# A change to a kernel

A Trainium2 kernel in raw Bass. Each change is traced through the code before it is run; then its result is given, and at the end why.

## The inputs

From the reference program:

~~~python
D_MODEL = 1024
BATCH = 1
SEQ = 256
DEPTH = 2
N_MIXERS = 2
N_POOL_LAYERS = (DEPTH + 1) // 2
N_MLA_LAYERS = DEPTH // 2
POOL_WINDOWS = (2, 4, 8, 16)
N_POOL_GROUPS = len(POOL_WINDOWS)
POOL_GROUP = D_MODEL // N_POOL_GROUPS
N_HEADS = D_MODEL // 128
QK_NOPE_DIM = 128
QK_ROPE_DIM = 64
V_HEAD_DIM = 128
Q_LORA_RANK = 3 * D_MODEL // 8
KV_LORA_RANK = D_MODEL // 8
QK_HEAD_DIM = QK_NOPE_DIM + QK_ROPE_DIM
ROPE_THETA = 10000.0
Q_BLOCK = 128
D_FF = ((8 * D_MODEL // 3 + 255) // 256) * 256
RMS_EPS = 1e-6
DEPTH_2 = 1
MEM_LEN = 256
NSA_HEADS = 8
NSA_KV_HEADS = 2
NSA_HEAD_DIM = 64
NSA_REP = NSA_HEADS // NSA_KV_HEADS
CMP_BLOCK = 32
CMP_STRIDE = 16
SEL_BLOCK = 64
N_SELECT = 16
WINDOW = 512
NSA_WIDTH = NSA_HEADS * NSA_HEAD_DIM
KV_WIDTH = NSA_KV_HEADS * NSA_HEAD_DIM
GMLP_WIDTH = 256
GMLP_GROUPS = 4
GMLP_CHUNK = 128
CONV_WIDTH = 256
CONV_TAPS = 31
MIX_WIDTH = NSA_WIDTH + GMLP_WIDTH + CONV_WIDTH
IN_WIDTH = sum(IN_SPLITS)
XATTN_HEADS = 4
D_FF_2 = 2816
def setup_inputs(seed=0):
    out = dict(first_inputs(seed))
    for name, value in second_inputs(seed + 1).items():
        if name != "x":
            out[name + "_2"] = value
    return out
def setup_inputs(seed=0):
    import zlib
    import numpy as np
    out = dict(_drawn_inputs(seed))
    spreads = {}
    factors = {'norm_mix': 2.823,
     'norm_ffn': 2.699,
     'pool_scale': 2.942,
     'mla_q_norm': 8.0,
     'mla_kv_norm': 8.0,
     'mix_norm_g_2': 3.068,
     'gmlp_ln_g_2': 8.0,
     'gmlp_ln_b_2': 8.0,
     'gmlp_bs_2': 8.0,
     'conv_dw_b_2': 3.306,
     'conv_ln_g_2': 5.937,
     'conv_ln_b_2': 7.751,
     'mix_out_g_2': 3.68,
     'xattn_norm_g_2': 8.0,
     'mem_norm_g_2': 8.0,
     'ffn_norm_g_2': 4.936,
     'ffn_dw_b_2': 5.005,
     'final_norm_g_2': 2.894}
    for name, (base, spread) in spreads.items():
        noise = np.random.default_rng([zlib.crc32(name.encode()), seed]).standard_normal(out[name].shape)
        drawn = base * np.exp(spread * noise) if base else spread * noise
        out[name] = __import__('jax').numpy.asarray(drawn.astype(out[name].dtype))
    for name, factor in factors.items():
        out[name] = (out[name] * factor).astype(out[name].dtype)
    return out
~~~

## The kernel

This version passes the check below. Parts that the changes do not touch are left out, as marked.

~~~python
from contextlib import ExitStack
import numpy as np
import concourse.bass as bass
from concourse import mybir
F32 = mybir.dt.float32
F32R = mybir.dt.float32r
I32 = mybir.dt.int32
ACT = mybir.ActivationFunctionType
ALU = mybir.AluOpType
AX = mybir.AxisListType
P = 128
SEQ = 256
NT = SEQ // P
# ... lines 14 to 47 left out
TAPS = 31
# ... lines 49 to 56 left out
POOL_TAPS = 18
VECTOR_TAPS = [(k, 0) for k in range(TAPS)] + [(k, 1) for k in range(POOL_TAPS, TAPS)]
# ... lines 59 to 64 left out
C_CDW = 78
# ... lines 66 to 107 left out
def weight_blocks(w):
# ... lines 109 to 161 left out
    cols("z_u", win, zg, GW)
# ... lines 163 to 172 left out
def build(nc, w, consts, bands, out):
    blocks = weight_blocks(w)
    names = [b[0] for b in blocks]
    at = {name: names.index(name) for name in names}
# ... lines 177 to 180 left out
    out_dram = out.rearrange("b (t p) d -> p (b t) d", p=P)
    def gate_up(layer):
        if layer < 2:
            return (w["ffn_w_gate"][layer], w["ffn_w_up"][layer])
        return (w["ffn_w_up_2"][0][:, 0:FF], w["ffn_w_up_2"][0][:, FF:2 * FF])
    def down_rows(layer):
        return w["ffn_w_down"][layer] if layer < 2 else w["ffn_w_down_2"][0]
    with ExitStack() as ctx:
        def sb(name, shape, dt=F32):
            return ctx.enter_context(nc.sbuf_tensor(name, shape, dt))
        def sem(name):
            return ctx.enter_context(nc.semaphore(name))
        raw = [sb(f"raw{s}", [P, 2048]) for s in range(3)]
        wh = [sb(f"wh{s}", [P, 2048], F32R) for s in range(3)]
        wl = [sb(f"wl{s}", [P, 2048], F32R) for s in range(3)]
        xt = sb("x_tok", [P, NT, D])
        xhl = sb("xhl", [P, 2, KD, SEQ], F32R)
        xh, xl = xhl[:, 0, :, :], xhl[:, 1, :, :]
        mh = sb("mh", [P, KD, SEQ], F32R)
        ml = sb("ml", [P, KD, SEQ], F32R)
        km = sb("k_mem", [P, KD, SEQ])
        vm = sb("v_mem", [P, NT, D])
        ksw = sb("ksw", [P, GROUPS, 2, SEQ])
        s2 = [sb(f"s2_{g}", [P, HALF]) for g in range(GROUPS)]
        identr = sb("identr", [P, P], F32R)
        maskr = sb("maskr", [P, P], F32R)
        con = sb("con", [P, NCONST])
        col = sb("col", [P, NCOLS])
        gain = sb("gain", [P, D])
        junk = sb("junk", [P, HALF])
        tapped = sb("tapped", [P, SEQ])
        ss = sb("ss", [P, 16, NT, 2])
        st1 = sb("st1", [P, 16, NT])
        st2 = sb("st2", [P, 16, NT])
        rstd = sb("rstd", [P, 16, NT])
        mhalf = sb("mhalf", [P, 16])
# ... lines 217 to 223 stand in the diff
        def at_(name, shape, dt=F32, off=None):
            if off is not None:
                cursor[0] = off
            n = 4
            for d in shape[1:]:
                n *= d
            t = nc.alloc_sbuf_tensor_at(name, shape, dt, offset=base + cursor[0])
            cursor[0] += (n + 31) // 32 * 32
            assert cursor[0] <= REGION - 32, (name, cursor[0])
            return t
        memt = at_("mem_tok", [P, NT, D], off=0)
        band = at_("band", [P, NPOOL])
        bandr = at_("bandr", [P, NPOOL])
        pscale = at_("pscale", [P, D])
        prow = [at_(f"prow{i}", [P, P]) for i in range(4)]
        posi = at_("posi", [P, NT], I32)
        posf = at_("posf", [P, NT])
        ang = at_("ang", [P, NT, ROPE // 2])
        kk = at_("kk", [P, NT, ROPE // 2])
        r0 = at_("r0", [P, NT, ROPE // 2])
        r1 = at_("r1", [P, NT, ROPE // 2])
        draw = [at_(f"draw{s}", [P, D], off=(0 if s == 0 else None)) for s in range(3)]
        dh = [at_(f"dh{s}", [P, D], F32R) for s in range(3)]
        dl = [at_(f"dl{s}", [P, D], F32R) for s in range(3)]
        th = [at_(f"th{s}", [P, SEQ]) for s in range(3)]
        pr = [at_(f"pr{s}", [P, SEQ]) for s in range(3)]
        ga = at_("ga", [P, SEQ])
        cg = [at_(f"cg{s}", [P, SEQ]) for s in range(3)]
        cu = [at_(f"cu{s}", [P, SEQ]) for s in range(3)]
        gs = at_("gs", [P, SEQ])
        us = at_("us", [P, SEQ])
        hh = [at_(f"hh{s}", [P, SEQ], F32R) for s in range(3)]
        hl = [at_(f"hl{s}", [P, SEQ], F32R) for s in range(3)]
        XN = 9 * D * 4
        xn = at_("xn", [P, NT, D], off=XN)
        ds = at_("ds", [P, NT, MLA_DOWN], off=0)
        qn = at_("qn", [P, HEADS, SEQ])
        qr = at_("qr", [P, NT, HEADS * ROPE])
        qrt = at_("qrt", [P, HEADS // 2, SEQ])
        kn = at_("kn", [P, HEADS, SEQ])
        vv = at_("vv", [P, NT, HEADS * P])
        kr = at_("kr", [P, NT, 3 * ROPE])
        krt = at_("krt", [P, 2, SEQ])
        ra = at_("ra", [P, HEADS * ROPE])
        rb = at_("rb", [P, HEADS * ROPE])
        sc = [at_(f"sc{s}", [P, 3 * P]) for s in range(2)]
        pt = [at_(f"pt{s}", [P, 3 * P]) for s in range(2)]
        stat = at_("stat", [P, HEADS, 4, NT])
        mst = at_("mst", [P, 4, 2, NT])
        qt = at_("qt", [P, REP, SEQ], off=0)
        kvc = at_("kvc", [P, 2, SEQ])
        vsw = at_("vsw", [P, NT, 2 * P])
        x4 = at_("x4", [P, 2, GROUPS, SEQ])
        fl = at_("fl", [P, 2, CMP_KT, GROUPS, NCMP])
        cw1 = at_("cw1", [P, 2, CMP_KT, DH])
        cw2 = at_("cw2", [DH, 2, DH])
        hg = at_("hg", [DH, 4, 2 * GROUPS * NCMP])
        kcm = at_("kcm", [P, GROUPS, NCMP])
        hvr = at_("hvr", [DH, NSA_HEADS * NCMP])
        vbd = at_("vbd", [P, NSA_HEADS * DH])
        hc = at_("hc", [P, 2, PAD + SEQ])
        yc = at_("yc", [P, 2, SEQ])
        gate = at_("gate", [P, NT, 24])
        glf = at_("glf", [24, SEQ])
        acc2 = at_("acc2", [P, HALF])
        yn = at_("yn", [P, NT, D], off=XN)
        e1 = at_("e1", [P, HALF])
        e2 = at_("e2", [P, HALF])
        e3 = at_("e3", [P, HALF])
        wst = at_("wst", [P, GG, P])
        bsc = at_("bsc", [P, GG])
        lng = at_("lng", [P, 2, 2, GW])
# ... lines 296 to 301 stand in the diff
        ws = acc2[:, :]
        cm = [cw1[:, 0, :, :].rearrange("p k d -> p (k d)")[:, 240 * i:240 * i + 240] for i in range(4)]
        qx = at_("qx", [P, KD, SEQ], off=0)
        sx = [at_(f"sx{s}", [P, NT, SEQ]) for s in range(2)]
        px = [at_(f"px{s}", [P, NT, SEQ]) for s in range(2)]
        xst = at_("xst", [P, XHEADS, 4, NT])
        bank = [ctx.enter_context(nc.psum_tensor(f"bank{i}", [P, HALF], F32)) for i in range(8)]
        raw_full = [sem(f"raw_full{s}") for s in range(3)]
        hi_done, lo_done, block_used = sem("hi_done"), sem("lo_done"), sem("block_used")
        d_full = [sem(f"d_full{s}") for s in range(3)]
        d_hi, d_lo, down_done = sem("d_hi"), sem("d_lo"), sem("down_done")
        tanh_done, gated, prod_done = sem("tanh_done"), sem("gated"), sem("prod_done")
        gate_done, gate_sum, up_sum = sem("gate_done"), sem("gate_sum"), sem("up_sum")
        h_hi, h_ready = sem("h_hi"), sem("h_ready")
        conv_in, conv_tap = sem("conv_in"), sem("conv_tap")
        x_loaded, con_loaded, band_loaded = sem("x_loaded"), sem("con_loaded"), sem("band_loaded")
        mem_loaded, rows_loaded, pscale_loaded = sem("mem_loaded"), sem("rows_loaded"), sem("pscale_loaded")
        late_rows_loaded = sem("late_rows_loaded")
        gain_loaded, pos_loaded = sem("gain_loaded"), sem("pos_loaded")
        last_gain_loaded = sem("last_gain_loaded")
        tapped_done = sem("tapped_done")
        cols_t, cols_done, taps_halved = sem("cols_t"), sem("cols_done"), sem("taps_halved")
        pool_scaled = sem("pool_scaled")
        sq_done, rstd_done = sem("sq_done"), sem("rstd_done")
        res_done, xn_done = sem("res_done"), sem("xn_done")
        t_done, t_hi, t_lo = sem("t_done"), sem("t_hi"), sem("t_lo")
        bank_sum = sem("bank_sum")
        gained = sem("gained")
        mem_out = sem("mem_out")
        region_free = sem("region_free")
        scaled = sem("scaled")
        rope_a, rope_s = sem("rope_a"), sem("rope_s")
        ds_out, mla_sq, mla_rs, mla_scaled = sem("ds_out"), sem("mla_sq"), sem("mla_rs"), sem("mla_scaled")
        cq_t, cq_hi, cq_lo = sem("cq_t"), sem("cq_hi"), sem("cq_lo")
        kr_done, kr_t, kr_out = sem("kr_done"), sem("kr_t"), sem("kr_out")
        qk_mm, qk_out = sem("qk_mm"), sem("qk_out")
        v_mm, v_out = sem("v_mm"), sem("v_out")
# ... lines 339 to 343 left out
        z_ws, ws_loaded, ws_cut = sem("z_ws"), sem("ws_loaded"), sem("ws_cut")
        hc_done, cv_tap, cv_tap_pool = sem("hc_done"), sem("cv_tap"), sem("cv_tap_pool")
# ... lines 346 to 356 left out
        o_cmp, comp_in = sem("o_cmp"), sem("comp_in")
# ... lines 358 to 457 left out
        def _(act):
# ... lines 459 to 499 left out
            def after(name):
                hi(at[name] + 3)
# ... lines 502 to 705 left out
            def gelu_square(i):
                act.wait_ge(block_used, at[("z_v", "z_u")[i]] + 1)
                act.wait_ge(*((hc_done, 1) if i == 0 else (gz_d, 3)))
                act.activation(e1[:, :], bank[3][:, :], ACT.Square).then_inc(gz_a, 1)
            def gelu_tanh(i):
                act.wait_ge(gz_d, 3 * i + 2)
                act.activation(e1[:, :], e2[:, :], ACT.Tanh, scale=GELU_S).then_inc(gz_a, 1)
            nsa_exp(0, 0)
            act.wait_ge(block_used, at["z_vsw"] + 1)
            act.activation(vsw[:, :, :].rearrange("p a s -> p (a s)"), bank[7][:, :], ACT.Copy).then_inc(z_out, 1)
            after("z_vsw")
            nsa_exp(0, 1)
            act.wait_ge(block_used, at["z_gl"] + 1)
            act.activation(glf[:, :], bank[3][0:24, 0:SEQ], ACT.Tanh, scale=0.5).then_inc(gl_a, 1)
            after("z_gl")
            act.wait_ge(block_used, at["z_kcvc"] + 1)
            act.activation(kvc[:, :, :].rearrange("p a s -> p (a s)"), bank[2][:, :], ACT.Copy).then_inc(z_out, 1)
            nsa_pt(0, 0)
            nsa_exp(1, 0)
            after("z_kcvc")
            nsa_pt(0, 1)
            nsa_exp(1, 1)
            gelu_square(0)
            nsa_pt(1, 0)
            gelu_tanh(0)
            nsa_exp(2, 0)
            after("z_v")
            nsa_pt(1, 1)
            nsa_exp(2, 1)
            act.wait_ge(cmp_mm, 1)
            hs = bank[2][0:DH, 0:60]
            act.activation(hg[:, 0, :], hs, ACT.Square).then_inc(cmp_a, 1)
            act.wait_ge(cmp_d, 2)
            act.activation(hg[:, 1, :], hg[:, 2, :], ACT.Tanh, scale=GELU_S).then_inc(cmp_a, 1)
            nsa_pt(2, 0)
            nsa_exp(3, 0)
            gelu_square(1)
# ... lines 743 to 755 stand in the diff
                                   accum_out=lst[:, 32 + 2 * s + t:33 + 2 * s + t]).then_inc(y_sq, 1)
            nsa_pt(3, 0)
            nsa_exp(4, 0)
            nsa_pt(3, 1)
            nsa_exp(4, 1)
            act.wait_ge(cm_e, 1)
            act.activation(cm[1], cm[0], ACT.Exp, scale=NSA_SCALE).then_inc(cm_e, 1)
            nsa_pt(4, 0)
            nsa_exp(5, 0)
            act.wait_ge(gy_done, GG)
            y_squares(1, 512, 768)
            mem_block(6)
            nsa_pt(4, 1)
            nsa_exp(5, 1)
            act.wait_ge(pc_t, NT)
# ... lines 771 to 781 stand in the diff
                act.wait_ge(y_nsa, t + 1)
                act.activation(junk_for(y_sq, 5 + t, HALF), yn[:, t, 0:HALF], ACT.Square,
                               accum_out=lst[:, 32 + t:33 + t]).then_inc(y_sq, 1)
            split_t(6, xh, C_MOUT, 4, range(4), 4)
            after("mem7")
            for i in WOUT_ORDER[:3]:
                after(f"wout{i}")
            squares(7, xt, res_done, 17)
            split_t(7, xh, C_XN, 0)
            after(f"wout{WOUT_ORDER[3]}")
            def x_q(h):
                act.wait_ge(block_used, at[f"xq{h}"] + 1)
                act.activation(qx[:, 2 * h:2 * h + 2, :].rearrange("p a s -> p (a s)"), bank[QUERY_BANK[h]][:, :], ACT.Copy) \
                   .then_inc(q_out, 1)
                if h < 2:
                    after(f"xq{h}")
            def x_exp(h):
                act.wait_ge(a_max, h + 1)
                for t in range(NT):
                    act.activation(sx[h % 2][:, t, :], bank[4 + h % 2][:, t * SEQ:(t + 1) * SEQ], ACT.Exp, scale=XSCALE,
                                   bias=xst[:, h, 1, t:t + 1], accum_out=xst[:, h, 2, t:t + 1]) \
                       .then_inc(a_exp, 1)
            def x_pt(h):
                act.wait_ge(a_t, h + 1)
                if h >= 2:
                    act.wait_ge(ao_mm, h - 1)
                act.activation(px[h % 2][:, :, :].rearrange("p a s -> p (a s)"), bank[6][:, :], ACT.Copy) \
                   .then_inc(a_out, 1)
            def x_o(h):
                act.wait_ge(ao_mm, h + 1)
                act.activation(mh[:, 2 * h:2 * h + 2, :].rearrange("p a s -> p (a s)"), bank[7][:, :], ACT.Copy) \
                   .then_inc(ao_hi, 1)
            x_q(0)
            x_q(1)
            x_exp(0)
            for h in range(1, XHEADS + 1):
                if h >= 2:
# ... lines 819 to 832 left out
        def _(dve):
# ... lines 834 to 860 left out
            def residual(r, last, count):
                for t in range(NT):
                    for c in range(2):
# ... lines 864 to 868 left out
                        dve.tensor_tensor(part, bank[2 * t + c][:, :], part, ALU.add).then_inc(res_done, 1)
# ... lines 870 to 895 left out
            def ffn(layer, before):
                n0, m0 = at[f"ffn{layer}"], STEPS * layer
                def step(j, i, jj):
# ... lines 899 to 901 left out
                    if layer < 2:
                        gate, both = bank[4 + 2 * (jj % 2)], bank[5 + 2 * (jj % 2)]
                        dve.wait_ge(gate_done, m + 1)
                        dve.tensor_reduce(gs[:, :], gate[:, :].rearrange("p (a s) -> p s a", a=2), AX.X, ALU.add) \
# ... lines 906 to 910 left out
                        dve.tensor_reduce(us[:, :], both[:, :].rearrange("p (a s) -> p s a", a=2), AX.X, ALU.add) \
# ... lines 912 to 914 left out
                    else:
                        dve.wait_ge(conv_in, 2 * j + 2)
                        for half, (src, dst) in enumerate(((g, cg[s]), (u, cu[s]))):
                            for back in (1, 2):
# ... lines 919 to 921 left out
                                dve.scalar_tensor_tensor(
                                    out=dst[:, back:SEQ], in0=src[:, 0:SEQ - back],
                                    scalar=col[:, bass.ds(j + c, 1)], in1=dst[:, back:SEQ],
                                    op0=ALU.mult, op1=ALU.add).then_inc(conv_tap, 1)
# ... lines 926 to 928 left out
                    dve.scalar_tensor_tensor(out=ga[:, :], in0=th[s][:, :], scalar=1.0, in1=g,
                                             op0=ALU.add, op1=ALU.mult).then_inc(gated, 1)
# ... lines 931 to 974 left out
            def after(name):
                lo(at[name] + 3)
# ... lines 977 to 984 left out
            then(dve.tensor_scalar(kk[:, :, :], ang[:, :, :], float(1.0 / (2 * np.pi)), magic, ALU.mult, ALU.add))
            then(dve.tensor_scalar(kk[:, :, :], kk[:, :, :], -magic, None, ALU.add))
            rest = 2 * np.pi
            src = ang
            for bits in (2 ** 5, 2 ** 14, 2 ** 23, None):
                part = float(np.float32(rest)) if bits is None else float(np.floor(rest * bits) / bits)
                rest -= part
                then(dve.scalar_tensor_tensor(out=r0[:, :, :], in0=kk[:, :, :], scalar=-part, in1=src[:, :, :],
                                              op0=ALU.mult, op1=ALU.add))
# ... lines 994 to 998 left out
            dve.tensor_scalar(r1[:, :, :], r1[:, :, :], float(np.pi / 2), None, ALU.add).then_inc(rope_a, 1)
# ... lines 1000 to 1041 left out
            def rope(src, dst, nh, t):
# ... lines 1043 to 1052 left out
                return dve.tensor_tensor(dst, ra[:, 0:n], rb[:, 0:n], ALU.add)
# ... lines 1054 to 1081 left out
            def mla_max(h):
# ... lines 1083 to 1085 left out
                for t, (a, b) in enumerate(((0, P), (P, 3 * P))):
                    ins = dve.tensor_tensor_reduce(sc[h % 2][:, a:b], bank[4 + h % 2][:, a:b], mask[:, a:b], MLA_SCALE,
                                                   3.0 * NEG, ALU.add, ALU.max, stat[:, h, 0, t:t + 1])
# ... lines 1089 to 1098 left out
                dve.wait_ge(o_hi, h + 1)
                dve.tensor_tensor(xl[:, h, :], bank[7][:, (h % 2) * SEQ:(h % 2 + 1) * SEQ], xh[:, h, :].bitcast(F32),
                                  ALU.subtract).then_inc(o_lo, 1)
            for h in range(2):
                mla_max(h)
                mla_norm(h)
            for h in range(HEADS):
                if h + 2 < HEADS:
                    mla_max(h + 2)
                mla_o(h)
                if h + 2 < HEADS:
                    mla_norm(h + 2)
                if h in (2, 4, 6):
                    after(("uq2", "ukv", "wo0")[h // 2 - 1])
            after("wo1")
            after("wo2")
            residual(2, block_used, at["wo3"] + 1)
            dve.sem_inc(region_free, 1)
            norm(4, 4, C_FFN + 8)
            after("wo3")
            ffn(1, "mem3")
            residual(3, down_done, 3 + 2 * STEPS)
            dve.wait_ge(gain_loaded, 16)
            times_gain()
            dve.memset(kcm[:, :, :], 0.0).then_inc(kcm_zero, 1)
            dve.memset(hc[:, :, 0:PAD], 0.0)
            normalise(6)
            after("mem4")
            split_t(5, xh, xl, C_MIXN, 0)
            after("mem5")
            times_rstd()
            after("z_a")
            dve.wait_ge(z_out, 1)
            then(dve.scalar_tensor_tensor(out=hc[:, :, PAD:PAD + SEQ], in0=e1[:, :].rearrange("p (a s) -> p a s", a=2),
                                          scalar=1.0, in1=bank[4][:, :].rearrange("p (a s) -> p a s", a=2),
                                          op0=ALU.add, op1=ALU.mult))
            dve.sem_inc(hc_done, 1)
# ... lines 1136 to 1152 stand in the diff
                for g in range(GROUPS):
                    a = g * REP + j0
                    ins = dve.tensor_reduce(nst[:, 0, t, br, a:a + n], bank[g][:, :].rearrange("p (j s) -> p j s", j=n),
                                            AX.X, ALU.max)
                then(ins)
                top, bias = [nst[:, i, t, br, :].rearrange("p (g j) -> p g j", g=GROUPS)[:, :, j0:j0 + n] for i in (0, 1)]
                dve.tensor_scalar(bias, top, -NSA_SCALE, None, ALU.mult).then_inc(n_max, 1)
            def gelu_in(i):
                dve.wait_ge(gz_a, 2 * i + 1)
                dve.tensor_scalar(e3[:, :], e1[:, :], GELU_C, 1.0, ALU.mult, ALU.add).then_inc(gz_d, 1)
                dve.wait_ge(gz_d, 3 * i + 1)
                dve.tensor_tensor(e2[:, :], e3[:, :], bank[3][:, :], ALU.mult).then_inc(gz_d, 1)
            def gelu_out(i):
                dve.wait_ge(gz_a, 2 * i + 2)
                dve.scalar_tensor_tensor(out=(vg, uu)[i], in0=e1[:, :].rearrange("p (t c) -> p t c", t=NT), scalar=1.0,
                                         in1=bank[3][:, :].rearrange("p (t c) -> p t c", t=NT), op0=ALU.add,
                                         op1=ALU.mult).then_inc(gz_d, 1)
                dve.wait_ge(gz_d, 3 * i + 3)
            gv = gate[:, :, :].rearrange("p t (h b) -> p t b h", b=3)
            def acc_evict(t, br):
                dve.wait_ge(o_all, (2, 4, 8, 12)[2 * t + br])
                r = nst[:, 3, t, br, :]
                then(dve.reciprocal(r, nst[:, 2, t, br, :]))
                then(dve.tensor_tensor(r, r, gv[:, t, 1 + br, :], ALU.mult))
                r = r.rearrange("p (h d) -> p h d", d=1).to_broadcast([P, NSA_HEADS, DH])
                dst = (yn[:, t, 0:HALF], acc2[:, :])[br]
                dve.tensor_tensor(dst.rearrange("p (h d) -> p h d", d=DH),
                                  bank[4 + br][:, :].rearrange("p (h d) -> p h d", d=DH), r, ALU.mult) \
                   .then_inc(acc_out, 1)
                if br == 1:
                    dve.wait_ge(acc_out, 2 * t + 2)
                    return dve.tensor_tensor(yn[:, t, 0:HALF], yn[:, t, 0:HALF], acc2[:, :], ALU.add)
            def comp_add(t):
                dve.wait_ge(o_cmp, t + 1)
                return dve.tensor_tensor(yn[:, t, 0:HALF], bank[2 + t][:, :], yn[:, t, 0:HALF], ALU.add)
            conv(0, 2)
            after("z_gt")
            conv(2, 8)
            after("z_q0")
            conv(8, 12)
            after("z_q1")
            conv(12, 18)
            after("z_ksw")
            nsa_max(0)
            conv(18, 24)
            after("z_vsw")
            conv(24, 26)
            after("z_gl")
            dve.wait_ge(gl_t, 1)
            dve.tensor_scalar(gate[:, :, :], bank[3][:, SEQ:SEQ + NT * 24].rearrange("p (t c) -> p t c", t=NT), 1.0, 0.5,
# ... lines 1203 to 1209 stand in the diff
                              [list(x4[:, a, :, :].ap[0]), [2, CMP_KT], [SEQ, GROUPS], [CMP_STRIDE, NCMP]])
                pe_ = col[:, C_PE + a * CMP_KT:C_PE + (a + 1) * CMP_KT]
                pe_ = bass.AP(pe_.tensor, pe_.offset, [list(pe_.ap[0]), [1, CMP_KT], [0, GROUPS], [0, NCMP]])
# ... lines 1213 to 1219 stand in the diff
            for t in range(NT):
                dve.bn_stats(lst[:, 6 * t:6 * t + 6], vg[:, t, :])
            then(dve.memset(lst[:, 60:61], 0.0))
            for t in range(NT):
# ... lines 1224 to 1230 stand in the diff
            dve.wait_ge(cmp_d, 1)
            dve.tensor_tensor(hg[:, 2, :], hg[:, 3, :], hs, ALU.mult).then_inc(cmp_d, 1)
            dve.wait_ge(cmp_a, 2)
            half = GROUPS * NCMP
            dve.scalar_tensor_tensor(out=hg[:, 3, 0:half], in0=hg[:, 1, 0:half], scalar=1.0, in1=hs[:, 0:half],
                                     op0=ALU.add, op1=ALU.mult).then_inc(cmp_d, 1)
            def per_head(ap):
                return ap.rearrange("p (a n) -> p a n", a=1).to_broadcast([DH, REP, NCMP])
            for g in range(GROUPS):
                c = half + g * NCMP
                dve.scalar_tensor_tensor(out=hvr[:, g * REP * NCMP:(g + 1) * REP * NCMP]
                                         .rearrange("p (a n) -> p a n", a=REP), in0=per_head(hg[:, 1, c:c + NCMP]),
                                         scalar=1.0, in1=per_head(hs[:, c:c + NCMP]), op0=ALU.add, op1=ALU.mult)                    .then_inc(cmp_d, 1)
            nsa_max(3)
            dve.wait_ge(ln_rs, 1)
            dve.wait_ge(z_params, 64)
            for t in range(NT):
                then(dve.tensor_scalar(vg[:, t, :], vg[:, t, :], lst[:, 12 + 2 * t:13 + 2 * t], lst[:, 20 + t:21 + t],
                                       ALU.subtract, ALU.mult))
            then(dve.tensor_tensor(vg, vg, lng[:, 0, 0:1, :].to_broadcast([P, NT, GW]), ALU.mult))
            dve.tensor_tensor(vg, vg, lng[:, 0, 1:2, :].to_broadcast([P, NT, GW]), ALU.add).then_inc(vn_done, 1)
# ... lines 1252 to 1259 stand in the diff
                              bank[2][0:120, SEQ:SEQ + DH].rearrange("p (h d) -> p h d", h=1)
# ... lines 1261 to 1266 stand in the diff
            for g in range(GG):
                c = g * GW // GG
                dve.scalar_tensor_tensor(out=yn[:, :, 512 + c:512 + c + GW // GG],
# ... lines 1270 to 1275 stand in the diff
                return ap.rearrange("p (t h n) -> p t h n", t=NT, h=NSA_HEADS)
            def m2(ap):
                return ap.rearrange("p (a n) -> p a n", n=NCMP)
            def over_heads(c0):
                return con[:, c0:c0 + NT * NCMP].rearrange("p (t a n) -> p t a n", t=NT, a=1) \
                    .to_broadcast([P, NT, NSA_HEADS, NCMP])
            def per_row(ap):
                return ap.rearrange("p (a b) -> p a b", b=1).to_broadcast([P, NT * NSA_HEADS, NCMP])
            mx = lst[:, 64:80]
            for g in range(GROUPS):
                bias = con[:, K_CB:K_CB + NT * NCMP].rearrange("p (t a n) -> p t a n", t=NT, a=1) \
                    .to_broadcast([P, NT, REP, NCMP])
                sc_g = bank[2][:, 0:n240].rearrange("p (t h g n) -> p t h g n", t=NT, h=REP, g=GROUPS)[:, :, :, g, :]
                then(dve.tensor_tensor(m3(cm[2])[:, :, g * REP:(g + 1) * REP, :], sc_g, bias, ALU.add))
            then(dve.tensor_reduce(mx, m2(cm[2]), AX.X, ALU.max))
            dve.tensor_tensor(m2(cm[0]), m2(cm[2]), per_row(mx), ALU.subtract).then_inc(cm_e, 1)
            nsa_max(5)
            dve.wait_ge(cm_e, 2)
            then(dve.tensor_tensor(m3(cm[2]), m3(cm[1]), over_heads(K_C01), ALU.mult))
            then(dve.tensor_reduce(mx, m2(cm[2]), AX.X, ALU.add))
            then(dve.tensor_scalar(mx, mx, TINY, None, ALU.max))
            then(dve.reciprocal(mx, mx))
            then(dve.tensor_tensor(mx.rearrange("p (t h) -> p t h", t=NT), mx.rearrange("p (t h) -> p t h", t=NT),
                                   gv[:, :, 0, :], ALU.mult))
            dve.tensor_tensor(m2(cm[3]), m2(cm[2]), per_row(mx), ALU.mult).then_inc(pc_done, 1)
            dve.wait_ge(ycs_t, 1)
            for t in range(NT):
                dve.bn_stats(lst[:, 6 * t:6 * t + 6], bank[3][:, t * CW_:(t + 1) * CW_])
            then(dve.memset(lst[:, 60:61], 0.0))
            for t in range(NT):
                dve.bn_aggr(lst[:, 40 + 2 * t:42 + 2 * t], lst[:, 6 * t:6 * t + 6]).then_inc(vn_done, 1)
            acc_evict(1, 0)
            dve.wait_ge(ln_rs, 2)
            e3v = e3[:, :].rearrange("p (t c) -> p t c", t=NT)
            e2v = e2[:, :].rearrange("p (t c) -> p t c", t=NT)
            for t in range(NT):
                then(dve.tensor_scalar(e3[:, t * GW:(t + 1) * GW], bank[3][:, t * GW:(t + 1) * GW],
                                       lst[:, 40 + 2 * t:41 + 2 * t], lst[:, 44 + t:45 + t], ALU.subtract,
                                       ALU.mult))
            then(dve.tensor_tensor(e3v, e3v, lng[:, 1, 0:1, :].to_broadcast([P, NT, GW]), ALU.mult))
            dve.tensor_tensor(e2v, e3v, lng[:, 1, 1:2, :].to_broadcast([P, NT, GW]), ALU.add) \
               .then_inc(cvln_done, 1)
# ... lines 1318 to 1336 stand in the diff
                   .then_inc(y_scaled, 1)
            split_t(6, xh, xl, C_MOUT, 4, range(4), 4)
            after("mem7")
            for i in WOUT_ORDER[:2]:
                after(f"wout{i}")
            residual(4, block_used, at[f"wout{WOUT_ORDER[3]}"] + 1)
            normalise(7)
            split_t(7, xh, xl, C_XN, 0)
            for i in WOUT_ORDER[2:]:
                after(f"wout{i}")
            def x_max(h):
                dve.wait_ge(a_mm, h + 1)
                then(dve.tensor_reduce(xst[:, h, 0, :], bank[4 + h % 2][:, :].rearrange("p (t s) -> p t s", t=NT), AX.X,
                                       ALU.max))
                dve.tensor_scalar(xst[:, h, 1, :], xst[:, h, 0, :], -XSCALE, None, ALU.mult).then_inc(a_max, 1)
            def x_norm(h):
                dve.wait_ge(a_exp, 2 * h + 2)
                then(dve.reciprocal(xst[:, h, 3, :], xst[:, h, 2, :]))
                for t in range(NT):
                    dve.tensor_scalar(sx[h % 2][:, t, :], sx[h % 2][:, t, :], xst[:, h, 3, t:t + 1], None, ALU.mult) \
                       .then_inc(a_norm, 1)
            def x_o(h):
                dve.wait_ge(ao_hi, h + 1)
                dve.tensor_tensor(ml[:, 2 * h:2 * h + 2, :].rearrange("p a s -> p (a s)"), bank[7][:, :],
                                  mh[:, 2 * h:2 * h + 2, :].rearrange("p a s -> p (a s)").bitcast(F32),
                                  ALU.subtract).then_inc(ao_lo, 1)
            after("xq0")
            after("xq1")
            x_max(0)
            x_norm(0)
            for h in range(1, XHEADS + 1):
                if h >= 2:
                    after(("xq2", "xq3", "xo0")[h - 2])
                if h < XHEADS:
                    x_max(h)
                    x_norm(h)
                x_o(h - 1)
# ... lines 1374 to 1383 left out
        def _(pool):
# ... lines 1385 to 1389 left out
            def inverse_rms(q):
                for t in range(NT):
                    one = slice(t, t + 1)
                    pool.wait_ge(sq_done, 4 * q + 2 * t + 2)
                    then(pool.tensor_scalar(st1[:, q, one], ss[:, q, t, 0:1], ss[:, q, t, 1:2], EPS, ALU.add, ALU.add))
                    pool.tensor_tensor(rstd[:, q, one], st1[:, q, one], mhalf[:, 0:1], ALU.pow).then_inc(rstd_done, 1)
            def inverse_rms_after_norm():
                for t in range(NT):
# ... lines 1398 to 1400 left out
                    then(pool.tensor_scalar(st1[:, 6, one], ss[:, 6, t, 0:1], ss[:, 6, t, 1:2], r, ALU.add, ALU.mult))
                    then(pool.tensor_scalar(st1[:, 6, one], st1[:, 6, one], r, EPS, ALU.mult, ALU.add))
# ... lines 1403 to 1419 left out
            for part, width in ((0, QLR), (1, KVR)):
                pool.wait_ge(mla_sq, 2 * part + 2)
                then(pool.tensor_scalar(mst[:, 1, part, :], mst[:, 0, part, :], 1.0 / width, EPS, ALU.mult, ALU.add))
# ... lines 1423 to 1438 left out
            def conv(k0, k1):
                for k in range(k0, k1):
                    tap = col[:, C_CDW + 2 * k + 1:C_CDW + 2 * k + 2]
                    if k == 0:
                        ins = pool.tensor_scalar(yc[:, 1, :], hc[:, 1, 0:SEQ], tap, col[:, C_CDB + 1:C_CDB + 2],
                                                 ALU.mult, ALU.add)
                    else:
                        pool.wait_ge(cv_tap_pool, k)
                        pool.tensor_scalar(tapped[:, :], hc[:, 1, k:k + SEQ], tap, None, ALU.mult) \
                            .then_inc(tapped_done, 1)
                        pool.wait_ge(tapped_done, k)
                        ins = pool.tensor_tensor(yc[:, 1, :], yc[:, 1, :], tapped[:, :], ALU.add)
                    ins.then_inc(cv_tap_pool, 1)
            def layer_norm_rstd(i, src, dst):
                pool.wait_ge(vn_done, 2 if i == 0 else 5)
                var = lst[:, src:src + 4].rearrange("p (t b) -> p t b", b=2)[:, :, 1]
                then(pool.tensor_scalar(lst[:, 16 + 2 * i:18 + 2 * i], var, 1.0, 4.0 * EPS if i == 0 else EPS,
                                        ALU.mult, ALU.add))
# ... lines 1457 to 1459 left out
            conv(0, POOL_TAPS)
# ... lines 1461 to 1463 left out
            then(pool.tensor_scalar(lst[:, 56:60], lst[:, 34:38], 1.0 / 256, 4.0 * EPS, ALU.mult, ALU.add))
            pool.tensor_tensor(lst[:, 50:54], lst[:, 56:60], mhalf[:, 0:4], ALU.pow).then_inc(y_rs, 1)
            for t in range(NT):
                pool.wait_ge(y_sq, 5 + t)
                then(pool.tensor_scalar(lst[:, 54 + t:55 + t], lst[:, 32 + t:33 + t], 1.0 / 512, EPS, ALU.mult, ALU.add))
# ... lines 1469 to 1478 left out
        def _(pe):
# ... lines 1480 to 1912 left out
            nsa_pv(1, 0)
            pe.wait_ge(gz_d, 3)
            tokens_half("z_u", 3, 0, xh, xl)
            nsa_pv(1, 1)
            nsa_scores(3)
            nsa_turn(2, 0)
            tokens_half("z_u", 3, 1, xh, xl)
            nsa_turn(2, 1)
            nsa_pv(2, 0)
            tokens_half("mem6", 7, 0, mh, ml)
            pe.wait_ge(cmp_d, 5)
            for g in range(GROUPS):
                pe.matmul(bank[2][g * DH:(g + 1) * DH, 64:64 + NCMP], cw2[:, 0, :], hg[:, 3, g * NCMP:(g + 1) * NCMP],
                          start=True, stop=True)
            ins = pe.matmul(bank[2][0:120, SEQ:SEQ + DH], hvr[:, :], cw2[:, 1, :], start=True, stop=True)
            ins.then_inc(cmp_mm, 1)
            nsa_pv(2, 1)
            nsa_scores(4)
            nsa_turn(3, 0)
            pe.wait_ge(vn_done, 3)
            pe.wait_ge(gz_d, 6)
            for g in range(GG):
                c = g * GW // GG
                ins = pe.matmul(bank[3][:, :].rearrange("p (t c) -> p t c", t=NT)[:, :, c:c + GW // GG], wst[:, g, :],
                                vg[:, :, c:c + GW // GG], start=True, stop=True, skip_group_check=True)
            ins.then_inc(mix_mm, 1)
            nsa_turn(3, 1)
            nsa_pv(3, 0)
            pe.wait_ge(cmp_out, 1)
            pe.wait_ge(vbd_set, 1)
            for t, j in ((t, j) for t in range(NT) for j in range(REP)):
                c = (t * REP + j) * GROUPS * NCMP
                ins = pe.matmul(bank[2][:, c:c + GROUPS * NCMP], qt[:, j, t * P:(t + 1) * P],
                                kcm[:, :, :].rearrange("p g n -> p (g n)"), start=True, stop=True)
            ins.then_inc(sc_mm, 1)
            nsa_pv(3, 1)
# ... lines 1949 to 1955 stand in the diff
                                       yc[:, c, t * P:(t + 1) * P], ident)
            ins.then_inc(ycs_t, 1)
            tokens_half("mem6", 7, 1, mh, ml)
            nsa_turn(4, 1)
            nsa_pv(4, 0)
            pe.wait_ge(pc_done, 1)
            for t in range(NT):
                pe.transpose(bank[2][0:120, t * P:(t + 1) * P], cm[3][:, t * 120:(t + 1) * 120], ident).then_inc(pc_t, 1)
            pe.wait_ge(mem_out, 7)
            tokens_half("mem7", 7, 0, mh, ml)
            nsa_pv(4, 1)
            def nsa_comp(t):
                pe.matmul(bank[2 + t][:, :], pct[0:120, t * P:(t + 1) * P], vbd[0:120, :], start=True, stop=True) \
                  .then_inc(o_cmp, 1)
            nsa_turn(5, 0)
            pe.wait_ge(pc_out, 1)
            nsa_comp(0)
            nsa_turn(5, 1)
            nsa_pv(5, 0)
            pe.wait_ge(cvln_done, 1)
            nsa_comp(1)
            nsa_pv(5, 1)
            pe.wait_ge(comp_in, NT)
            pe.wait_ge(y_scaled, 4)
            turn(yn, 0, range(4, KD))
            tokens_half("mem7", 7, 1, mh, ml)
            pe.wait_ge(t_lo, KD * 6 + 4)
            row_block("wout2", 2, xh, xl, True, False, (1,), False)
            row_block("wout3", 3, xh, xl, False, False, (1,), False)
            pe.wait_ge(y_scaled, 6)
            turn(yn, 4, range(4))
            row_block("wout2", 2, xh, xl, True, False, (0,))
            row_block("wout3", 3, xh, xl, False, False, (0,))
            pe.wait_ge(t_lo, KD * 7)
            row_block("wout0", 0, xh, xl, False, False)
            row_block("wout1", 1, xh, xl, False, True)
# ... lines 1992 to 2074 left out
~~~

## The check

Each version is built for the chip and then run in the instruction-level simulator with its race detector on. The run must end, and the outputs must be finite and agree with the reference within bounds. A version can fail by a data race, a semaphore race, a deadlock, NaN or inf, wrong values, a read of memory that it has not written, or a refusal by the build. The simulator fills memory that was never written with NaN and refuses most reads of bytes that still belong to an earlier tile. The race detector takes semaphore waits and drains, with what follows from them, as order. Queue order serves between TensorE's matmuls and transposes, except in the row-tile case below; on another engine it does not order a compute instruction's write after an earlier compute instruction's read, whatever the distance. It also counts as data races, when nothing orders them, two engines on one PSUM bank and 32-partition quadrant, reads included; two matmuls from different row tiles of one tiling mode into one bank and quadrant; and two Pool instructions in which different Q7 cores both read or both write the same 16 partitions, the cores being counted from each operand's start partition. A wait on an engine's compute instruction covers its earlier compute instructions. Most reads of SBUF or PSUM bytes last written under another tensor's name are refused, padding included.

## Change 1, to the kernel above

~~~diff
--- before.py
+++ after.py
@@ -217,7 +217,7 @@
         cs = sb("cs", [P, NT, ROPE])
         sn = sb("sn", [P, NT, ROPE])
         base = nc.sbuf_base
-        REGION = 58688
+        REGION = 59296
         ctx.enter_context(nc.sbuf_tensor("region", [P, REGION // 4], F32))
         base = (base + 31) // 32 * 32
         cursor = [0]
@@ -296,6 +296,7 @@
         p2 = [gain[:, g * HALF:(g + 1) * HALF] for g in range(GROUPS)]
         nst = at_("nst", [P, 4, NT, 2, NSA_HEADS])
         lst = at_("lst", [P, 80])
+        yd = at_("yd", [P, SEQ])
         x4_flat = x4[:, :, :, :].rearrange("p a g s -> p (a g s)")
         vg, uu = [x4_flat[:, i * HALF:(i + 1) * HALF].rearrange("p (t c) -> p t c", t=NT) for i in range(2)]
         pct = kvc[:, 0, :]
@@ -743,13 +744,13 @@
             nsa_pt(2, 1)
             gelu_tanh(1)
             nsa_exp(3, 1)
-            after("z_u")
             act.wait_ge(cmp_mm, 2)
             act.wait_ge(kcm_zero, 1)
             for g in range(GROUPS):
                 rows_ = slice(g * DH, (g + 1) * DH)
                 ins = act.activation(kcm[rows_, g, :], bank[2][rows_, 64:64 + NCMP], ACT.Copy, scale=0.5)
             ins.then_inc(cmp_out, 1)
+            after("z_u")
             def y_squares(s, a, b):
                 for t in range(NT):
                     act.activation(junk_for(y_sq, 2 * s + t - 1, b - a), yn[:, t, a:b], ACT.Square,
@@ -771,11 +772,11 @@
             act.activation(pct[0:120, :], bank[2][0:120, 0:SEQ], ACT.Copy).then_inc(pc_out, 1)
             act.wait_ge(cvln_done, 1)
             act.activation(e1[:, :], e2[:, :], ACT.Tanh, scale=0.5).then_inc(cv_a, 1)
-            after("mem6")
             nsa_pt(5, 0)
             act.wait_ge(cy_done, 1)
             y_squares(2, 768, 1024)
             nsa_pt(5, 1)
+            after("mem6")
             split_t(6, xh, C_MOUT, 0, range(4, KD))
             mem_block(7)
             for t in range(NT):
@@ -1136,17 +1137,21 @@
             def conv(first, last):
                 for k, c in VECTOR_TAPS[first:last]:
                     tap = col[:, C_CDW + 2 * k + c:C_CDW + 2 * k + c + 1]
-                    if k == 0:
+                    if (k, c) == (POOL_TAPS, 1):
+                        ins = dve.tensor_scalar(yd[:, :], hc[:, 1, k:k + SEQ], tap, None, ALU.mult)
+                    elif k == 0:
                         ins = dve.tensor_scalar(yc[:, 0, :], hc[:, 0, 0:SEQ], tap, col[:, C_CDB:C_CDB + 1],
                                                 ALU.mult, ALU.add)
                     else:
-                        if (k - 1, c) in VECTOR_TAPS:
-                            dve.wait_ge(cv_tap, VECTOR_TAPS.index((k - 1, c)) + 1)
-                        else:
-                            dve.wait_ge(cv_tap_pool, k)
-                        ins = dve.scalar_tensor_tensor(out=yc[:, c, :], in0=hc[:, c, k:k + SEQ], scalar=tap,
-                                                       in1=yc[:, c, :], op0=ALU.mult, op1=ALU.add)
+                        dve.wait_ge(cv_tap, VECTOR_TAPS.index((k - 1, c)) + 1)
+                        acc = (yc[:, 0, :], yd[:, :])[c]
+                        ins = dve.scalar_tensor_tensor(out=acc, in0=hc[:, c, k:k + SEQ], scalar=tap,
+                                                       in1=acc, op0=ALU.mult, op1=ALU.add)
                     ins.then_inc(cv_tap, 1)
+            def conv_join():
+                dve.wait_ge(cv_tap, len(VECTOR_TAPS))
+                dve.wait_ge(cv_tap_pool, POOL_TAPS)
+                dve.tensor_tensor(yc[:, 1, :], yc[:, 1, :], yd[:, :], ALU.add).then_inc(cv_tap, 1)
             def nsa_max(b):
                 t, br, j0, n = BATCHES[b]
                 dve.wait_ge(n_mm, b + 1)
@@ -1203,7 +1208,7 @@
                               ALU.add, ALU.mult).then_inc(gl_done, 1)
             dve.wait_ge(gl_done, 1)
             nsa_max(1)
-            conv(26, 30)
+            conv(26, 33)
             dve.wait_ge(shifted, 64)
             for a in range(2):
                 src = bass.AP(x4[:, a, :, :].tensor, x4[:, a, :, :].offset,
@@ -1213,7 +1218,7 @@
                 dve.tensor_tensor(fl[:, a, :, :, :], src, pe_, ALU.add).then_inc(fl_done, 1)
             dve.wait_ge(fl_done, 2)
             after("z_kcvc")
-            conv(30, 31)
+            conv(33, 34)
             gelu_in(0)
             nsa_max(2)
             gelu_out(0)
@@ -1224,7 +1229,7 @@
                 dve.bn_aggr(lst[:, 12 + 2 * t:14 + 2 * t], lst[:, 6 * t:6 * t + 6]).then_inc(vn_done, 1)
             acc_evict(0, 0)
             after("z_v")
-            conv(31, 36)
+            conv(34, 39)
             dve.wait_ge(cmp_a, 1)
             hs = bank[2][0:DH, 0:60]
             dve.tensor_scalar(hg[:, 3, :], hg[:, 0, :], GELU_C, 1.0, ALU.mult, ALU.add).then_inc(cmp_d, 1)
@@ -1252,8 +1257,6 @@
             then(acc_evict(0, 1))
             gelu_in(1)
             gelu_out(1)
-            after("z_u")
-            conv(36, len(VECTOR_TAPS))
             dve.wait_ge(cmp_mm, 2)
             dve.wait_ge(cmp_out, 1)
             dve.tensor_tensor(vbd[0:120, :].rearrange("p (h d) -> p h d", d=DH),
@@ -1261,6 +1264,8 @@
                               .to_broadcast([120, NSA_HEADS, DH]),
                               con[0:120, K_BLK:K_BLK + NSA_HEADS].rearrange("p (h d) -> p h d", d=1)
                               .to_broadcast([120, NSA_HEADS, DH]), ALU.mult).then_inc(vbd_set, 1)
+            conv(39, len(VECTOR_TAPS))
+            conv_join()
             nsa_max(4)
             dve.wait_ge(mix_mm, 1)
             dve.wait_ge(z_ws, 48)
@@ -1270,6 +1275,7 @@
                                          in0=bank[3][:, :].rearrange("p (t c) -> p t c", t=NT)[:, :, c:c + GW // GG],
                                          scalar=bsc[:, g:g + 1], in1=uu[:, :, c:c + GW // GG], op0=ALU.add,
                                          op1=ALU.mult).then_inc(gy_done, 1)
+            after("z_u")
             n240 = NT * NSA_HEADS * NCMP
             dve.wait_ge(sc_mm, 1)
             def m3(ap):
@@ -1318,19 +1324,18 @@
             dve.wait_ge(cv_a, 1)
             dve.scalar_tensor_tensor(out=yn[:, :, 768:1024], in0=e1[:, :].rearrange("p (t c) -> p t c", t=NT),
                                      scalar=1.0, in1=e2v, op0=ALU.add, op1=ALU.mult).then_inc(cy_done, 1)
-            after("mem6")
-            for t in range(NT):
-                ins = comp_add(t)
-                ins.then_inc(comp_in, 1)
+            comp_add(0).then_inc(comp_in, 1)
             dve.sem_inc(y_nsa, 1)
             dve.wait_ge(y_rs, 1)
             for t in range(NT):
                 for i, a, b in ((1, 512, 768), (2, 768, 1024)):
                     dve.tensor_scalar(yn[:, t, a:b], yn[:, t, a:b], lst[:, 48 + 2 * i + t:49 + 2 * i + t], None,
                                       ALU.mult).then_inc(y_scaled, 1)
+            comp_add(1).then_inc(comp_in, 1)
             dve.wait_ge(comp_in, NT)
             acc_evict(1, 1).then_inc(y_nsa, 1)
             split_t(6, xh, xl, C_MOUT, 0, range(4, KD))
+            after("mem6")
             for t in range(NT):
                 dve.wait_ge(y_rs, 2 + t)
                 dve.tensor_scalar(yn[:, t, 0:HALF], yn[:, t, 0:HALF], lst[:, 48 + t:49 + t], None, ALU.mult) \
@@ -1949,7 +1954,7 @@
             nsa_scores(5)
             nsa_turn(4, 0)
             pe.wait_ge(gy_done, GG)
-            pe.wait_ge(cv_tap, len(VECTOR_TAPS))
+            pe.wait_ge(cv_tap, len(VECTOR_TAPS) + 1)
             for t in range(NT):
                 for c in range(2):
                     ins = pe.transpose(bank[3][:, t * CW_ + c * P:t * CW_ + (c + 1) * P],
~~~

### Trace

1. Hunks in order.
   - REGION goes from 58688 to 59296.
   - New `yd` [P, SEQ] follows `lst`.
   - ACT `after("z_u")` moves behind the `kcm` copies.
   - ACT `after("mem6")` moves behind `nsa_pt(5, 1)`.
   - DVE `conv` accumulates c=1 in `yd`. `conv_join` adds it to `yc[:, 1, :]` and increments `cv_tap`.
   - Tap ranges become 26-33, 33-34, 34-39 and 39-44.
   - DVE `after("z_u")` moves behind the `gy_done` loop. `vbd` now precedes the last taps.
   - `comp_add(0)` and `comp_add(1)` are split around the `y_scaled` loop. DVE `after("mem6")` follows `split_t(6, ...)`.
   - PE waits for `cv_tap` at `len(VECTOR_TAPS) + 1`.

2. Region bytes. XN = 9*1024*4 = 36864, and `yn` ends at 45056. `e1`, `e2` and `e3` end at 51200, `wst` (GG = 4) at 53248, `bsc` at 53280, `lng` at 57376, `nst` at 57888, `lst` at 58208 and `yd` at 59232. The assert allows 59296 - 32 = 59264. The FFN layout ends at 36864 + 21*1024 = 58368. Rounding the base adds at most 31, and 59263 stays inside the region.

3. Whole SBUF. The printed tensors outside `con` and `col` total 149184 bytes. With the region that is 208480, against about 212,800. `con` and `col` have widths set on lines left out, so the total cannot be formed. Growth is 608 bytes, and about 4,300 remain for those two. This stays a small open risk.

4. Does `yd` meet another name's bytes? It occupies 58208-59232, and `hl[2]` occupies 57344-58368, so 160 bytes overlap. DVE has passed `residual(3, down_done, ...)` before any mixer work, so PE's layer-1 reads of `hl[2]` are finished. The first access to `yd` is `dve.tensor_scalar(yd[:, :], ...)`, which writes all 256 columns. The last read of `yd` is the join. PE waits on its increment, and DVE waits on `ycs_t`, long before layer 2 uses `hl[2]`. No stale name is read.

5. Tap trips. `VECTOR_TAPS` holds indices 0-30 for (k, 0) and 31-43 for (18..30, 1), 44 in all.
   - `conv(26, 33)` runs (26..30, 0), then index 31 = (18, 1), which starts `yd`, then index 32 = (19, 1), which waits for `cv_tap` 32.
   - `conv(33, 34)` runs (20, 1), waiting for 33.
   - `conv(34, 39)` runs taps 21-25.
   - `conv(39, 44)` runs taps 26-30, the last waiting for 43.
   
   The slices cover 0..43 once. The lookup `(k-1, c)` always exists outside the two starting cases. DVE is the only visible incrementer of `cv_tap`.

6. Does the join see both halves? `conv_join` waits for `cv_tap` 44 and `cv_tap_pool` 18. Pool's `conv(0, POOL_TAPS)` gives one increment per k, 18 in all, and those operations are the only other writers of `yc[:, 1, :]`. Pool includes the bias at k == 0, and `yd` starts from a bare product, so the bias is added once. The join brings `cv_tap` to 45, and PE waits for 44 + 1 = 45 before its transposes of `yc`. A stale threshold of 44 would not by itself have covered the join, but the last hunk closes that. `tensor_scalar` with a [P,1] scalar and the SBUF add are legal on DVE. The sum changes only in rounding order.

7. Could the moved Pool dependence close a cycle? DVE now needs `cv_tap_pool` 18 later than before. The printed Pool taps need only `hc` and Pool's own counts. `vbd` waits for `cmp_mm` 2 and `cmp_out` 1. PE reaches `cmp_mm` 2 after `cmp_d` 5, already given by DVE, and the ACT copies behind it need only `kcm_zero`. No `z_u` split stands in that path.

8. `after("z_u")` prepares the block three places on. The later `after` calls run mem6, mem7, then WOUT order. The mem7 split belongs to `after("z_v")`, which stays early on DVE. PE's mem6 and mem7 halves therefore do not need the delayed block, and its first visible use would be `wout2`, behind `t_lo`. ACT does its high part before `y_squares(1, ...)`. DVE does its low part after `mix_mm`, which PE reaches using mem6 half 0 only. Queue order of the block splits is preserved: z_v, z_u, mem6, mem7 on both engines. The loader lines are left out, so a parameter load queued behind the later `lo_done` cannot be tested.

9. `after("mem6")`. ACT performs it before `split_t(6, ...)`. PE's `nsa_turn(5, 1)`, which `nsa_pt(5, 1)` needs, precedes any `wout` block. DVE performs its low part after its own split of chunks 4-7. PE takes `t_lo` 52 from that split, then `wout2` and `wout3`. Block mem6 was consumed at PE's second half of mem6, so the slot is free. DVE then continues to `y_scaled` 6, which PE asks for after these blocks. No cycle appears.

10. `comp_add` split. `comp_add(0)` waits for `o_cmp` 1 and reads bank 2, and `comp_in` becomes 1. The bare `dve.sem_inc(y_nsa, 1)` follows at once. Could ACT square `yn[:, 0, 0:HALF]` before that add lands? The Trainium skill's PSUM page warns that a sequencer-only increment does not signal completion of earlier engine work. ACT, however, first passes `split_t(6, ..., range(4, KD))`, whose transposes PE issues after `pe.wait_ge(comp_in, NT)`. That count comes from the adds themselves, so the read is ordered.

11. `comp_add(1)` waits for `o_cmp` 2. PE issues `nsa_comp(1)` after `cvln_done`, before asking for `y_scaled`, so the scaling loop cannot block it. PE does not start `turn(yn, 0, ...)` until `comp_in` 2 and `y_scaled` 4, which also ends the reads of banks 2 and 3. The scaling touches columns 512:1024 and the adds touch 0:512. `wait_ge(comp_in, NT)` still guards `acc_evict(1, 1)`, the in-place follow-up on `yn[:, 1, 0:HALF]`. `acc_evict(1, 0)` is older than several waits on DVE's own instructions, so `comp_add(1)` reads finished data.

12. Forecast. No certain fault is found. The riskiest new access is PE's read of `yc[:, 1, :]` after the join, closed by `pe.wait_ge(cv_tap, len(VECTOR_TAPS) + 1)` and by the join's two waits. The remaining doubts are the unprinted widths of `con` and `col`, and the loader's queue. A pass is expected.

Verdict before the run: it passes the check (chance of passing: 87 in 100).

### Result

The version passed the check. It also gave the right result on a Trainium2 chip.

## Why change 1 passed

A near version failed with a data race:

~~~text
RaceCondition: Single-core race (core 0)
WRITE(acc2_126) without proper synchronization with prior op READ(xn_93) which is PE instruction #2843, but this WRITE is only synchronized with PE instructions through #2794. The current op is SDMA packets on SWDGE queue 0 (qPoolDynamic) engines 0,1,2,3,4,5,6,7,8,9,10,11,12,13,14,15 (#7 on engine 0).
Prior Instruction I-6530 :  PE Matmult wait:S[xn_done]>=17 out=[dt.float32@bank0_set:[[512, 128], [1, 128]]] in=[dt.float32@con_set:[[612, 128], [1, 128]], dt.float32@xn_93_set:[[2048, 128], [1, 128]]] start_tensor_calc=True stop_tensor_calc=True is_transpose=True tile_size=(128, 128) tile_position=(0, 0) 
[cut]
~~~

From that version to this one:

~~~diff
--- before.py
+++ after.py
@@ -218,5 +218,5 @@
         sn = sb("sn", [P, NT, ROPE])
         base = nc.sbuf_base
-        REGION = 58688
+        REGION = 59296
         ctx.enter_context(nc.sbuf_tensor("region", [P, REGION // 4], F32))
         base = (base + 31) // 32 * 32
@@ -284,5 +284,4 @@
         hc = at_("hc", [P, 2, PAD + SEQ])
         yc = at_("yc", [P, 2, SEQ])
-        yd = at_("yd", [P, SEQ])
         gate = at_("gate", [P, NT, 24])
         glf = at_("glf", [24, SEQ])
@@ -298,4 +297,5 @@
         nst = at_("nst", [P, 4, NT, 2, NSA_HEADS])
         lst = at_("lst", [P, 80])
+        yd = at_("yd", [P, SEQ])
         x4_flat = x4[:, :, :, :].rearrange("p a g s -> p (a g s)")
         vg, uu = [x4_flat[:, i * HALF:(i + 1) * HALF].rearrange("p (t c) -> p t c", t=NT) for i in range(2)]
~~~

`at_` keeps one running cursor, and `off=XN` resets it without comparing the cursor with the reset point. Inserting a tensor between `qt` and `acc2` therefore moves `acc2` towards the `xn`/`yn` bytes, and the only assert tests the region's end.

With `PAD` = 30 and `CMP_KT` = 16, inferred from the tap count and block length, `acc2` here spans 34016 to 36064, 800 bytes below `XN` = 36864. The near version put the 1024-byte `yd` after `yc`. Then `acc2` spans 35040 to 37088 and covers the first 224 bytes of `xn`.

The message names that pair: an SDMA write to `acc2_126` on the Pool queue, and PE instruction #2843 reading `xn_93` with `wait:S[xn_done]>=17`. The code gives `acc2` a second name, `ws`; the write is likely the load into `ws`, whose lines are left out. It was ordered only through PE #2794. The deciding rule is the checker's: two accesses to the same bytes, one of them a write, need an order, and names give none.

Here `yd` stands after `lst`, at 58208 to 59232, so nothing shifts. `REGION = 59296` admits it: the assert's limit is 59264, where the old one was 58656. The overlap with `hl[2]` is closed by `residual(3, down_done, 3 + 2 * STEPS)`, which DVE passes before it writes `yd`.

The trace in hindsight. The forecast was right. Steps 2 and 4 decided the placement: `yd` ends at 59232 under the 59264 limit, and its 160 shared bytes with `hl[2]` are ordered. Steps 5 and 6 closed the taps and the join. The trace never looked at the room between `acc2` and `XN`, where the near version broke; step 12 named the `yc` read as riskiest.

Step 8's block order, and the `split_t` waits behind step 10, rest on left-out lines. The pass settles the open doubts of steps 3 and 8 for the simulator: the `con` and `col` space and the loader queue. The chip run gave the right result too.

To carry over. When a tensor is added to a cursor-based overlay, recompute the end of every tensor before the next fixed-offset reset, not only the region's end, and check who still uses the bytes beyond it.
